# A change to a kernel

A Trainium2 kernel in raw Bass. Each change is traced through the code before it is run; then its result is given, and at the end why.

## The inputs

From the reference program:

~~~python
D_MODEL = 1024
BATCH = 1
SEQ = 256
DEPTH = 2
CHUNK = 64
Q_BLOCK = 128
A_HEADS = 8
A_HEAD_DIM = 64
A_WIDTH = A_HEADS * A_HEAD_DIM
IDX_HEADS = 8
IDX_DIM = 64
TOPK_MAX = 256
B_WIDTH = 512
B_GROUPS = 8
SHORT_CONV = 3
C_WIDTH = 512
POOL_WINDOWS = (2, 4, 8, 16)
C_GROUPS = len(POOL_WINDOWS)
C_GROUP_DIM = C_WIDTH // C_GROUPS
D_HEADS = 8
D_NOPE = 64
D_ROPE = 32
D_V = 64
Q_LORA = 384
KV_LORA = 256
ROPE_BASE = 10000.0
D_FF = 2816
FFN_CONV = 3
LN_EPS = 1e-5
RMS_EPS = 1e-6
DN_ALPHA = (2 * DEPTH) ** 0.25
DN_BETA = (8 * DEPTH) ** -0.25
NEG = -1e30
EVEN_SIZES = (A_WIDTH, A_WIDTH, A_WIDTH, IDX_HEADS * IDX_DIM, IDX_DIM, IDX_HEADS,
              B_WIDTH, B_WIDTH, B_WIDTH)
EVEN_IN = sum(EVEN_SIZES)
EVEN_OUT = A_WIDTH + B_WIDTH
ODD_SIZES = (C_WIDTH, Q_LORA, KV_LORA, D_ROPE)
ODD_IN = sum(ODD_SIZES)
ODD_OUT = C_WIDTH + D_HEADS * D_V
N_EVEN = (DEPTH + 1) // 2
N_ODD = DEPTH // 2
DEPTH_2 = 1
HEAD_DIM = 64
N_HEADS_SB = 8
N_HEADS_FOX = 8
N_HEADS_MOBA = 8
def setup_inputs(seed=0):
    out = dict(first_inputs(seed))
    for name, value in second_inputs(seed + 1).items():
        if name != "x":
            out[name + "_2"] = value
    return out
def setup_inputs(seed=0):
    import zlib
    import numpy as np
    out = dict(_drawn_inputs(seed))
    spreads = {}
    factors = {'ada_b': 3.943,
     'ln_mix_g': 3.239,
     'ln_mix_b': 2.726,
     'ln_ffn_g': 3.396,
     'ln_ffn_b': 3.044,
     'q_norm_g': 8.0,
     'w_uq': 3.067,
     'kv_norm_g': 8.0,
     'norm_mix_2': 4.403,
     'norm_mlp_2': 9.459,
     'norm_final_2': 7.376}
    for name, (base, spread) in spreads.items():
        noise = np.random.default_rng([zlib.crc32(name.encode()), seed]).standard_normal(out[name].shape)
        drawn = base * np.exp(spread * noise) if base else spread * noise
        out[name] = __import__('jax').numpy.asarray(drawn.astype(out[name].dtype))
    for name, factor in factors.items():
        out[name] = (out[name] * factor).astype(out[name].dtype)
    return out
~~~

## The kernel

This version passes the check below. Parts that the changes do not touch are left out, as marked.

~~~python
from contextlib import ExitStack
import numpy as np
import concourse.bass as bass
from concourse import mybir
ALU = mybir.AluOpType
ACT = mybir.ActivationFunctionType
AX = mybir.AxisListType
F32 = mybir.dt.float32
F32R = mybir.dt.float32r
P = 128
S = 256
TT = S // P
D = 1024
KD = D // P
# ... lines 15 to 38 left out
UC = 256
CHUNKW = KD * UC
AC = 512
# ... lines 42 to 80 left out
N_KEPT = N_CONST - len(WINDOWS) * N_BAND
DSA, MLA, FOX, MOBA = range(4)
ATT_SET = {DSA: 0, MLA: 0, FOX: 0, MOBA: 1}
def build(nc, W, consts, out):
# ... lines 85 to 88 left out
    def slot(g):
        return CHUNKW // 2 * (g // 2 % 2) if units[g]["width"] <= CHUNKW // 2 and units[g]["name"] != "ffn2" else 0
# ... lines 91 to 99 left out
    G_QI = [unit("qi", ev_in, 1536 + UC * j, UC, KD) for j in range(2)]
# ... lines 101 to 151 left out
    def turn(name, bank):
        filled[bank] += name[0] != "pv" and not (name[0] == "acc" and name[2] == 3)
        turns[name] = (bank, used[bank], filled[bank])
        used[bank] += 1
    def att_turns(a):
        for h in range(HEADS):
            turn(("score", a, h), h % 4)
            turn(("tr", a, h), h % 4)
            if h % 2 == 0:
# ... lines 161 to 167 stand in the diff
    def ffn_turns(f):
        for i in range(4):
            turn(("acc", f, i), i)
    ht_turns(0)
    for h in range(HEADS):
        turn(("idx", h), h % 4)
    turn("wi", 6)
    att_turns(DSA)
    for half in range(2):
# ... lines 177 to 182 left out
    for half in range(2):
# ... lines 184 to 211 left out
    with ctx:
        def sb(name, shape, dt=F32):
            return ctx.enter_context(nc.sbuf_tensor(name, shape, dt))
        def sem(name):
            return ctx.enter_context(nc.semaphore(name))
        raw = [sb(f"raw{i}", [P, CHUNKW]) for i in range(2)]
        uh = [sb(f"unit_hi{i}", [P, CHUNKW], F32R) for i in range(2)]
        ul = [sb(f"unit_lo{i}", [P, CHUNKW], F32R) for i in range(2)]
        rawd = [sb(f"raw_down{i}", [P, D]) for i in range(2)]
        down = sb("down", [P, 2, 2, D], F32R)
        accg = sb("accg", [P, 6 * D])
        x = sb("x", [P, TT, D])
        hh = sb("h_hi", [P, KD, S], F32R)
        hl = sb("h_lo", [P, KD, S], F32R)
        hf = sb("h_full", [P, KD, S])
# ... lines 227 to 230 left out
        cst = sb("consts", [P, N_KEPT])
        work = sb("work", [P, 3072])
        grow = sb("gate_rows", [P, 2, D])
# ... lines 234 to 237 left out
        ident, ones = C("ident"), C("ones")
        ada = [att[:, 1, 0:CHUNKW], ada1[:, :], att[:, 0, 0:CHUNKW], accg[:, 4 * D:4 * D + CHUNKW]]
# ... lines 240 to 252 left out
        stage = [work[:, P * i:P * (i + 1)] for i in range(4)]
# ... lines 254 to 261 left out
        modT = cols[:, 37:37 + 64].rearrange("p (l j) -> p l j", l=2)
        conv_w = [cols[:, 112:112 + 132], cols[:, 244:244 + 132]]
        cond = cols[:, 440:448]
# ... lines 265 to 316 left out
        bank = [ctx.enter_context(nc.psum_tensor(f"bank{i}", [P, 512], F32)) for i in range(8)]
        bank_full = [sem(f"bank_full{i}") for i in range(8)]
# ... lines 319 to 323 left out
        hi_up, lo_up, hi_dn, lo_dn = sem("hi_up"), sem("lo_up"), sem("hi_dn"), sem("lo_dn")
# ... lines 325 to 330 left out
        mod_done, mod_row, gate_rows = sem("mod_done"), sem("mod_row"), sem("gate_rows")
        row_ready, h_hi, x_scaled, x_ready = (sem(n) for n in ("row_ready", "h_hi", "x_scaled", "x_ready"))
        h_lo_pool, h_lo_dve = sem("h_lo_pool"), sem("h_lo_dve")
# ... lines 334 to 349 left out
        def full(eng, name):
            b, _, k = turns[name]
            eng.wait_ge(bank_full[b], k)
            return bank[b]
        def evacuated(eng, name):
            b, k, _ = turns[name]
            eng.wait_ge(bank_free[b], k + 1)
        def free(name):
            return bank_free[turns[name][0]]
        def unit_full(eng, g):
            eng.wait_ge(bank_full[4 + g % 2], g // 2 + 1)
# ... lines 361 to 365 left out
        class Chain:
            def __init__(self, eng, semaphore):
                self.eng, self.sem, self.base, self.k = eng, semaphore, 0, 0
            def mark(self, ins):
                self.k += 1
                ins.then_inc(self.sem, 1)
                return self.k
# ... lines 373 to 382 left out
        def highs(n, kt):
            return kt // 2 + 1 if n == 0 else 4 + KD * (n - 1) + kt + 1
# ... lines 385 to 388 left out
        def halves(units_, counts):
            parts = iter([(g, part) for g in units_ for part in range(2)])
            return [[next(parts) for _ in range(n)] for n in counts]
        FILL = {DSA: halves(G_CX + G_BG, (3, 1, 2, 1, 2, 1, 1, 1)),
                MLA: [[(g, 1) for g in G_KN[1:] + G_VV], [], [(G_OO[0], (0, 1))], [], [(G_OO[0], (2, 3))], [(G_OO[0], (4,))], [], [(G_OO[0], (5,))]],
                FOX: halves(G_QKV[MOBA], (3, 1, 2, 1, 2, 1, 1, 1)), MOBA: halves(G_QKVS, (3, 1, 2, 1, 2, 1, 1, 1)),
                "stick": halves(G_GATE[:10], (3, 2, 3, 2, 3, 2, 3, 2))}
# ... lines 396 to 401 stand in the diff
        SUM_IDX = 8
        SUM_ATT = [9, 10, 11, 12]
        SUM_EVEN = [13, 14, 15]
        MOD_FFN = 16
        SUM_AFTER = [MOD_FFN + NB_FF, MOD_FFN + NB_FF + 1]
        MOD_FFN1 = MOD_FFN + NB_FF + 2
        def half_at(a):
            a += 2 * len(MOD_PE) if a >= MOD_START else 0
            return a // (2 * MOD_BLOCKS), a // 2 % MOD_BLOCKS, a % 2
        def block_at(layer, j):
            i = (j + 2 * layer) % MOD_BLOCKS if layer or j < MOD_BLOCKS - 2 else j - (MOD_BLOCKS - 2)
            return slice(AC * i, AC * (i + 1))
        def summed(eng, layer, j):
            n = 2 * (MOD_BLOCKS * layer + j + 1)
            eng.wait_ge(ada_acc, n if n <= MOD_START else n - 2 * len(MOD_PE))
        block = ctx.enter_context(nc.Block())
# ... lines 418 to 428 left out
        for layer in range(2):
# ... lines 430 to 436 left out
        def load_gates(eng, layer, w):
            eng.dma_start(grow[:, w, :], W["ada_b"][layer:layer + 1, (3 * w + 2) * D:(3 * w + 3) * D]
                          .partition_broadcast(P)).then_inc(grow_in[layer], 16)
        @block.sync
        def _(sp_):
            def load_unit(g):
                u, s, at, landed = units[g], g % 2, slot(g), raw_in[landing(g)]
                if before(g) >= 0:
                    sp_.wait_ge(lo_up, before(g) + 1)
                if u["kind"] == "pair":
                    dst = raw[s][:, :].rearrange("p (t a n) -> p t a n", t=KD, a=2)
                    for a in range(2):
                        src = u["src"][:, u["c0"][a]:u["c0"][a] + P].rearrange("(t p) n -> p t n", p=P)
                        sp_.dma_start(dst[:, :, a, :], src).then_inc(landed, 16)
                elif u["kind"] == "heads":
                    nkt, n = u["nkt"], u["n"]
                    for t in range(nkt):
                        dst = raw[s][:, at + t * n:at + (t + 1) * n].rearrange("p (h c) -> p h c", h=u["nh"])
                        src = u["src"][t * P:(t + 1) * P, u["h0"]:u["h0"] + u["nh"], u["c0"]:u["c0"] + u["hc"]]
                        sp_.dma_start(dst, src).then_inc(landed, 16)
                else:
                    nkt, n = u["nkt"], u["n"]
                    dst = raw[s][:, at:at + nkt * n].rearrange("p (t n) -> p t n", t=nkt)
                    src = u["src"][:, u["c0"]:u["c0"] + n].rearrange("(t p) n -> p t n", p=P)
                    m = nkt // 2
                    for a, b in ((0, m), (m, nkt)):
                        sp_.dma_start(dst[:, a:b, :], src[:, a:b, :]).then_inc(landed, 16)
# ... lines 464 to 469 left out
            def load_ada(a):
                s = a % 2
                if a >= 2:
                    sp_.wait_ge(ada_acc, a - 1)
                sp_.dma_start(ada[s].rearrange("p (t n) -> p t n", t=KD // 2), ada_half(a)).then_inc(ada_in[s], 16)
            sp_.dma_start(stage_c, W["c"].rearrange("a (b n) -> (a b) n", n=P)).then_inc(c_in, 16)
            i0, i1 = CONST_AT["ident"][0], CONST_AT["ones"][1]
            sp_.dma_start(cst[:, i0:i1], consts[:, i0:i1]).then_inc(c_in, 16)
# ... lines 478 to 487 stand in the diff
                     G_QKV[DSA][4]: SUM_ATT[1]}
            for g in range(G_KI, G_EO[-1] + 1):
                load_unit(g)
                if g in early:
                    load_ada(early[g])
                if g == G_QKV[DSA][1]:
                    i1 = CONST_AT["ones"][1]
                    sp_.dma_start(cst[:, i1:], consts[:, i1:N_KEPT]).then_inc(const_in, 16)
            for k in range(2):
                load_unit(FFN_G0[0] + k)
            def load_up(f, b, i, k):
                g0 = FFN_G0[f]
                s, u = (g0 + k) % 2, units[g0]
                sp_.wait_ge(lo_up, b + (g0 - 1))
# ... lines 502 to 559 left out
        def _(pool):
            def lo_unit(g):
# ... lines 562 to 565 left out
                nc.gpsimd.tensor_tensor(ul[g % 2][:, w], raw[g % 2][:, w], uh[g % 2][:, w].bitcast(F32),
                                        ALU.subtract).then_inc(lo_up, 1)
            def lo_down(d):
                pool.wait_ge(hi_dn, d + 1)
                s = d % 2
                nc.gpsimd.tensor_tensor(down[:, s, 1, :], rawd[s][:, :], down[:, s, 0, :].bitcast(F32),
                                        ALU.subtract).then_inc(lo_dn, 1)
            def power(n, src, w, eps):
                pool.wait_ge(var_ready, n + 1)
                nc.gpsimd.tensor_scalar(rstd[:, 0:w], src, eps, None, ALU.add).then_inc(pool_chain, 1)
                pool.wait_ge(pool_chain, n + 2)
                nc.gpsimd.tensor_tensor(rstd[:, 0:w], rstd[:, 0:w], half_neg[:, 0:w], ALU.pow).then_inc(rstd_ready, 1)
            def h_low(n):
                for q in range(3):
                    evacuated(pool, ("ht", n, q))
                    pool.wait_ge(h_hi, highs(n, 2 * q + 1))
# ... lines 582 to 584 left out
            def ffn(f):
# ... lines 586 to 588 left out
                def body(i, k):
# ... lines 590 to 592 left out
                    nc.gpsimd.tensor_tensor(ul[s][:, 0:w], raw[s][:, 0:w], uh[s][:, 0:w].bitcast(F32),
                                            ALU.subtract).then_inc(lo_up, 1)
                    pool.wait_ge(hi_dn, b + (d0 + 2))
                    nc.gpsimd.tensor_tensor(down[:, 1 - k, 1, :], rawd[1 - k][:, :], down[:, 1 - k, 0, :].bitcast(F32),
                                            ALU.subtract).then_inc(lo_dn, 1)
# ... lines 598 to 638 left out
        def _(act):
            link = Chain(act, act_chain)
            def hi_unit(g):
                if g >= NU:
                    return
                s, w = g % 2, slice(slot(g), slot(g) + units[g]["width"])
                act.wait_ge(raw_in[landing(g)], raw_need[g])
                if before(g) >= 0:
                    act.wait_ge(bank_full[4 + s], before(g) // 2 + 1)
                nc.scalar.activation(uh[s][:, w], raw[s][:, w], ACT.Copy).then_inc(hi_up, 1)
            def hi_down(d):
                s = d % 2
                act.wait_ge(rawd_in[s], 16 * (d // 2 + 1))
                if d >= 2:
                    act.wait_ge(down_done, d - 1)
# ... lines 654 to 677 stand in the diff
                        evacuated(act, ("ht", n, q))
                    for i in range(2):
                        kt = 2 * q + i
                        dst, src = hh[:, kt, :], o[:, S * i:S * (i + 1)]
                        if shift is None:
                            ins = nc.scalar.activation(dst, src, ACT.Copy, scale=scale[:, kt:kt + 1])
                        else:
# ... lines 685 to 690 stand in the diff
                                     ).then_inc(unit_free(g), 1)
                if then:
                    hi_unit(g + 2)
            def evac_qkv(g, a, j):
                evac(g, qT(a)[:, 2 * j:2 * j + 2, :] if j < 2 else kT(a)[:, 2 * j - 4:2 * j - 2, :] if j < 4
                     else vv(a)[:, :, UC * (j - 4):UC * (j - 3)], SCALE if j < 2 else 1.0)
            def other(g):
                unit_full(act, g)
                hi_unit(g + 2)
# ... lines 700 to 706 left out
            def evac_pt(a, h):
# ... lines 708 to 710 left out
                nc.scalar.activation(PT[h % 2], b[:, 0:384], ACT.Copy).then_inc(free(("tr", a, h)), 1)
            def out_high(a, p):
                act.wait_ge(pv_done, att_count(a, 2 * p + 1))
                b = bank[turns["pv", a, p][0]]
                nc.scalar.activation(ATT_OUT[a][0][:, p, :], b[:, 0:256], ACT.Copy).then_inc(o_hi, 1)
            def attention(a, filler):
                first = list(DONE[a][0])
# ... lines 718 to 740 left out
            def ffn(f, after_blocks=None):
                g0, d0, nb = FFN_G0[f], FFN_D0[f], FFN_NB[f]
                w = units[g0]["width"]
                half = units[g0]["kind"] == "pair"
                act0 = sum(FFN_NB[:f])
                hi_down(d0)
                def body(i, k, fixed):
                    b, s = 2 * i + k, (g0 + k) % 2
                    prod = bank[6][:, S * k:S * (k + 1)]
                    def act_high():
                        nc.scalar.activation(acth[k], prod, ACT.Copy).then_inc(act_hi, 1)
                    act.wait_ge(bank_full[4 + s], i + ((g0 + k) // 2 + 1))
                    if half:
                        cw = conv_w[f]
                        nc.scalar.activation(fv[k], bank[4 + s][:, 0:256], ACT.Copy,
                                             scale=cw[:, bass.ds(b + 2 * 44, 1)])
                        nc.scalar.activation(fg[k], bank[4 + s][:, 256:512], ACT.Copy,
                                             scale=cw[:, bass.ds(b + (2 * 44 + 22), 1)]).then_inc(tap_done, 1)
# ... lines 759 to 767 left out
                    else:
                        act.wait_ge(raw_in[s], i * 32 + (raw_need[g0 + k] + 32))
                        nc.scalar.activation(uh[s][:, 0:w], raw[s][:, 0:w], ACT.Copy).then_inc(hi_up, 1)
# ... lines 771 to 787 left out
                    else:
                        act.wait_ge(rawd_in[1 - k], i * 16 + (16 * ((d0 + k + 1) // 2) + 16))
                        act.wait_ge(down_done, b + d0)
                        nc.scalar.activation(down[:, 1 - k, 0, :], rawd[1 - k][:, :], ACT.Copy).then_inc(hi_dn, 1)
# ... lines 792 to 796 left out
                with act.Fori(peeled, nb // 2 - 1) as i:
                    for k in range(2):
                        body(i, k, False)
                for k in range(2):
                    body(nb // 2 - 1, k, True)
# ... lines 802 to 813 stand in the diff
            nc.scalar.activation(wiT, b[64:72, 0:256], ACT.Copy, scale=IDX_SCALE).then_inc(wi_rows, 1)
            nc.scalar.activation(kiT[0:64, :], b[0:64, 0:256], ACT.Copy)
            nc.scalar.activation(kiT[64:128, :], b[64:128, 256:512], ACT.Copy).then_inc(unit_free(G_KI), 1)
            hi_unit(G_KI + 2)
            b = full(act, "wi")
            nc.scalar.activation(wi, b[:, 0:16], ACT.Copy).then_inc(free("wi"), 1)
# ... lines 820 to 827 left out
            def cg(g):
# ... lines 829 to 831 left out
                nc.scalar.activation(cgb[i % 2], b[:, 0:256], ACT.Copy).then_inc(cg_ready, 1)
# ... lines 833 to 839 left out
            def load_sum(a):
                act.wait_ge(ada_acc, a - 1)
                act.dma_start(ada[a % 2].rearrange("p (t n) -> p t n", t=KD // 2), ada_half(a)).then_inc(ada_in[a % 2], 16)
# ... lines 843 to 858 left out
            def next_rows(layer):
                act.wait_ge(x_ready, TT * (1 + 2 * layer))
# ... lines 861 to 867 left out
            for g in G_Z:
                n = units[g]["n"]
                b = unit_full(act, g)
                nc.scalar.activation(zrow[:, :, at:at + n], b[:, 0:2 * n].rearrange("p (t n) -> p t n", t=TT),
                                     ACT.Copy).then_inc(unit_free(g), 1)
# ... lines 873 to 887 left out
            for tt in range(TT):
                nc.scalar.activation(latn[:, tt, 0:Q_LORA], zrow[:, tt, 0:Q_LORA], ACT.Copy, scale=rstd[:, tt:tt + 1])
                ins = nc.scalar.activation(latn[:, tt, Q_LORA:640], zrow[:, tt, Q_LORA:640], ACT.Copy,
                                           scale=rstd[:, 2 + tt:3 + tt])
# ... lines 892 to 915 left out
            for i in range(2):
                b = full(act, f"mix{i}")
                for j in range(2):
                    kt = 2 * i + j
                    ins = nc.scalar.activation(yh[:, kt, :], b[:, S * j:S * (j + 1)], ACT.Copy,
                                               scale=pool_scale[:, kt:kt + 1])
# ... lines 922 to 977 left out
            for c in range(4):
# ... lines 979 to 986 left out
                nc.scalar.activation(hh[:, 2 * c:2 * c + 2, :], bank[4 + g % 2][:, :].rearrange("p (k t) -> p k t", k=2),
                                     ACT.Copy).then_inc(mix_hi, 1)
# ... lines 989 to 994 left out
        def _(pe):
            def begin(name):
                b, k, _ = turns[name]
                if k:
                    pe.wait_ge(bank_free[b], k)
                return bank[b]
            def done(ins, name):
                ins.then_inc(bank_full[turns[name][0]], 1)
# ... lines 1003 to 1006 left out
            def unit_begin(g):
                pe.wait_ge(hi_up, g + 1)
                if g >= 2:
                    pe.wait_ge(bank_free[4 + g % 2], g // 2)
                return bank[4 + g % 2]
            def unit_cols(g, mh, ml, blocks=(0, P), ready=None, part=None):
                o = bank[4 + g % 2] if part else unit_begin(g)
                s, n = g % 2, units[g].get("n", UC)
                nkt = units[g].get("nkt", KD)
                for i, c in enumerate(blocks):
                    if part not in (None, i):
                        continue
                    for kt in range(nkt):
                        if ready and i == 0:
                            pe.wait_ge(*ready(kt))
                        a = slice(slot(g) + kt * n + c, slot(g) + kt * n + c + P)
                        if i == 0:
                            nc.tensor.matmul(o[:, 0:S], uh[s][:, a], mh[:, kt, :], start=kt == 0, stop=False)
                            nc.tensor.matmul(o[:, 0:S], uh[s][:, a], ml[:, kt, :], start=False, stop=False)
                        else:
                            mm = product(o[:, S * i:S * (i + 1)], uh[s][:, a], ul[s][:, a], mh[:, kt, :], ml[:, kt, :],
                                         kt == 0, kt == nkt - 1)
                    if i == 0:
                        pe.wait_ge(lo_up, g + 1)
                        for kt in range(nkt):
                            a = slice(slot(g) + kt * n + c, slot(g) + kt * n + c + P)
                            mm = nc.tensor.matmul(o[:, 0:S], ul[s][:, a], mh[:, kt, :], start=False, stop=kt == nkt - 1)
                if part != 0:
                    mm.then_inc(bank_full[4 + s], 1)
            def unit_rows(g, sth, stl, ready=None, order=None, part=None):
# ... lines 1037 to 1039 left out
                for tt in range(TT):
# ... lines 1041 to 1052 left out
                    if tt == 0:
                        pe.wait_ge(lo_up, g + 1)
# ... lines 1055 to 1057 left out
                if part != 0:
                    mm.then_inc(bank_full[4 + s], 1)
            def second_unit(g, rows=False):
                o, s, w = unit_begin(g), g % 2, units[g].get("n", UC)
                for weight in (uh, ul):
                    if weight is ul:
                        pe.wait_ge(lo_up, g + 1)
                    for i in range(2):
                        c = o[:, w * i:w * (i + 1)] if rows else o[:, S * i:S * (i + 1)]
                        for kt in range(KD):
                            a = slot(g) + kt * w
                            for h in (hh, hl) if weight is uh else (hh,):
                                first, last = kt == 0 and i == 0 and h is hh and weight is uh, weight is ul and kt == KD - 1
                                if rows:
                                    mm = nc.tensor.matmul(c, h[:, kt, P * i:P * (i + 1)], weight[s][:, a:a + w], start=first, stop=last and i == 1)
                                else:
                                    mm = nc.tensor.matmul(c, weight[s][:, a + P * i:a + P * (i + 1)], h[:, kt, :], start=first, stop=last and i == 1)
                mm.then_inc(bank_full[4 + s], 1)
            def keep_warm(n):
                for _ in range(n):
                    nc.tensor.matmul(bank[6][:, :], ident, cst[:, 0:512], start=True, stop=True)
            def h_low_ready(n, kt):
                q = kt // 2
                if n == 0:
                    pe.wait_ge(h_lo_dve, q + 1)
                elif q < 3:
                    pe.wait_ge(h_lo_pool, 3 * (n - 1) + q + 1)
                else:
                    pe.wait_ge(h_lo_dve, 4 + n)
            def first_units(n, gs, rows=False, low_last=False):
                parts = []
                for g in gs:
                    o, w = unit_begin(g), units[g].get("n", UC)
                    for i in range(TT if rows else w // P):
                        parts.append((g, o[:, w * i:w * (i + 1)] if rows else o[:, S * i:S * (i + 1)], w, i))
                if not low_last:
                    for g in gs:
                        pe.wait_ge(lo_up, g + 1)
                def multiply(part, kt, weight, h, start=False, stop=False):
                    g, o, w, i = part
                    a = slot(g) + kt * w
                    if rows:
                        return nc.tensor.matmul(o, h[:, kt, P * i:P * (i + 1)], weight[g % 2][:, a:a + w], start=start, stop=stop)
                    return nc.tensor.matmul(o, weight[g % 2][:, a + P * i:a + P * (i + 1)], h[:, kt, :], start=start, stop=stop)
                def final(part, mm):
                    g, _, w, i = part
                    if i == (TT if rows else w // P) - 1:
                        mm.then_inc(bank_full[4 + g % 2], 1)
                def ends(part):
                    return part[3] == (TT if rows else part[2] // P) - 1
                for kt in range(KD):
                    pe.wait_ge(h_hi, highs(n, kt))
                    for part in parts:
                        multiply(part, kt, uh, hh, start=kt == 0 and part[3] == 0)
                        if not low_last:
                            multiply(part, kt, ul, hh)
                for g in gs:
                    for kt in range(KD):
                        h_low_ready(n, kt)
                        for part in parts:
                            if part[0] != g:
                                continue
                            last = kt == KD - 1 and not low_last
                            mm = multiply(part, kt, uh, hl, stop=last and ends(part))
                            if last:
                                final(part, mm)
                if low_last:
                    for g in gs:
                        pe.wait_ge(lo_up, g + 1)
                    for kt in range(KD):
                        for part in parts:
                            mm = multiply(part, kt, ul, hh, stop=kt == KD - 1 and ends(part))
                            if kt == KD - 1:
                                final(part, mm)
            def transpose_rows(n, src, ready=None):
                o = [begin(("ht", n, q)) for q in range(4)]
                for tt in range(TT):
                    if ready is not None:
                        pe.wait_ge(row_ready, ready + tt)
                    for kt in range(KD):
                        c = S * (kt % 2) + P * tt
                        mm = nc.tensor.transpose(o[kt // 2][:, c:c + P], src[:, tt, P * kt:P * (kt + 1)], ident)
                        if tt == 1 and kt % 2 == 1:
                            done(mm, ("ht", n, kt // 2))
            def mod_columns(layer, parts, first=True, js=range(16)):
                name = ("modc", layer, parts[0])
                o = begin(name) if first else bank[turns[name][0]]
# ... lines 1145 to 1158 stand in the diff
            def mod_half(e):
                i, s = e // 2, e % 2
# ... lines 1161 to 1167 stand in the diff
                for half in range(2):
                    g = FFN_G0[f] + NB_FF - 2 + half
                    unit_evacuated(pe, g)
                    nc.tensor.matmul(bank[4 + g % 2][:, :], ones, accg[:, block_at(f, MOD_BLOCKS - 2 + half)],
                                     start=True, stop=True).then_inc(gate_rows, 1)
            def mod_rows(layer, w):
                for half in range(2):
                    block = 6 * w + 4 + half
# ... lines 1176 to 1235 left out
            def ffn(f):
# ... lines 1237 to 1239 left out
                def up(i, k):
                    b, s = 2 * i + k, (g0 + k) % 2
                    pe.wait_ge(lo_up, b + (g0 + 1))
# ... lines 1243 to 1247 left out
                    mm.then_inc(bank_full[4 + s], 1)
# ... lines 1249 to 1273 left out
                if f < 2:
                    late_rows(f)
                downward(nb // 2 - 1, 1, False, True)
            pe.wait_ge(c_in, 32)
            o = begin("cond")
# ... lines 1279 to 1298 stand in the diff
            o = begin("wi")
            for tt in range(TT):
                mm = nc.tensor.transpose(o[:, 8 * tt:8 * tt + 8], wiT[:, P * tt:P * (tt + 1)], ident[64:72, 64:72])
            done(mm, "wi")
            for g in (G_QI[1], G_KI):
# ... lines 1304 to 1325 left out
            def even_ready(kt):
# ... lines 1327 to 1329 left out
                b, k, _ = turns["pv", DSA, kt]
# ... lines 1331 to 1509 left out
        def _(dve):
# ... lines 1511 to 1517 left out
            def modulation_half(a, acc):
                s, cols_ = a % 2, block_at(*half_at(a)[:2])
                dve.wait_ge(ada_in[s], 16 * (a // 2 + 1))
                if a:
                    dve.wait_ge(ada_acc, a)
                for q in range(KD // 2):
                    ins = modulation_add(s, KD // 2 * s + q, q, acc, accg[:, cols_])
                    if q < KD // 2 - 1:
                        link(ins)
                ins.then_inc(ada_acc, 1)
            X_READY = (0, 1, 2)
            def mod_columns(layer, parts, norm=None):
                name = ("modc", layer, parts[0])
                o = full(dve, name)
                for i, part in enumerate(parts):
                    sh, sc = (modT[:, layer, 16 * part + 8 * k:16 * part + 8 * k + 8] for k in range(2))
                    link(V.scalar_tensor_tensor(sc, o[:, 16 * i + 8:16 * i + 16], 1.0, sc, ALU.add, ALU.add))
                    ins = V.tensor_tensor(sh, o[:, 16 * i:16 * i + 8], sh, ALU.add)
                    if part != parts[-1] or norm:
                        link.mark(ins)
                if norm:
                    kind, of = norm
                    gain, shift = (ln_cols[:, kind + k, of, :] for k in range(2))
                    link(V.tensor_tensor(fold, shift, sc, ALU.mult))
                    V.tensor_tensor(sc, sc, gain, ALU.mult)
                    ins = V.tensor_tensor(sh, sh, fold, ALU.add)
                ins.then_inc(free(name), 1)
                evacuated(dve, name)
            def mod_rows(layer, w):
                dve.wait_ge(grow_in[layer], 32 if layer == 0 else 16 * (1 + w))
                for half in range(2):
                    name = ("modr", layer, w, half)
                    o, c = full(dve, name), slice(512 * half, 512 * (half + 1))
                    V.scalar_tensor_tensor(grow[:, w, c], o[:, :], 1.0, grow[:, w, c], ALU.add, ALU.add
                                           ).then_inc(free(name), 1)
                for half in range(2):
                    evacuated(dve, ("modr", layer, w, half))
            def h_columns(n, scale, shift):
                def whole(q):
                    o = full(dve, ("ht", n, q))
                    for i in range(2):
                        kt = 2 * q + i
                        dst, src = hf[:, kt, :], o[:, S * i:S * (i + 1)]
                        if shift is None:
                            ins = V.tensor_scalar(dst, src, scale[:, kt:kt + 1], None, ALU.mult)
                        else:
                            ins = V.tensor_scalar(dst, src, scale[:, kt:kt + 1], shift[:, kt:kt + 1], ALU.mult, ALU.add)
# ... lines 1565 to 1580 stand in the diff
                link(V.bn_aggr(mv[:, tt, :], bnst[:, tt, 0:6 * chunks]))
            def layer_norm(n, rows):
                dve.wait_ge(ln_in, 32 * (rows + 1))
                dve.wait_ge(var_ready, n + 1)
                for tt in range(TT):
                    ins = V.scalar_tensor_tensor(x[:, tt, :], x[:, tt, :], mv[:, tt, 0:1], lnrow[:, 0, :],
                                                 ALU.subtract, ALU.mult)
# ... lines 1588 to 1592 left out
                for tt in range(TT):
                    V.scalar_tensor_tensor(x[:, tt, :], x[:, tt, :], rstd[:, tt:tt + 1], lnrow[:, 1, :],
                                           ALU.mult, ALU.add).then_inc(row_ready, 1)
# ... lines 1596 to 1602 left out
            def restore_rows(n, rows, passes=range(4)):
                for i in passes:
# ... lines 1605 to 1608 left out
                    tt, shift = i % 2, i // 2
                    if shift:
                        dve.wait_ge(x_scaled, TT * X_READY.index(rows) + tt + 1)
                    V.tensor_tensor(x[:, tt, :], x[:, tt, :], lnrow[:, shift, :], (ALU.mult, ALU.add)[shift]
                                    ).then_inc((x_scaled, x_ready)[shift], 1)
                if passes[-1] == 3:
                    dve.wait_ge(x_ready, TT * (X_READY.index(rows) + 1))
# ... lines 1616 to 1647 left out
            def normalize(a, h):
# ... lines 1649 to 1654 left out
                V.tensor_scalar(t[:, P:P + S], o[:, P:P + S], srec[:, h, 1:2], None, ALU.mult
                                ).then_inc(free(("score", a, h)), 1)
            def out_low(a, p):
                dve.wait_ge(o_hi, 4 * ATT_N[a] + p + 1)
                hi, lo = ATT_OUT[a]
                V.tensor_tensor(lo[:, p, :], bank[turns["pv", a, p][0]][:, 0:S], hi[:, p, :].bitcast(F32), ALU.subtract
                                ).then_inc(free(("pv", a, p)), 1)
# ... lines 1662 to 1702 left out
            def ffn(f, after_block=None):
                g0, d0, nb = FFN_G0[f], FFN_D0[f], FFN_NB[f]
                half = units[g0]["kind"] == "pair"
                act0 = sum(FFN_NB[:f])
                mod0 = (MOD_FFN, MOD_FFN1, 0)[f]
                def body(i, k, mod):
# ... lines 1709 to 1741 left out
                    V.tensor_tensor(actl[k], prod, acth[k].bitcast(F32), ALU.subtract).then_inc(act_lo, 1)
# ... lines 1743 to 1772 left out
                mark = gated(0) if f < 2 else None
                for j, (tt, i) in enumerate(chunks):
                    c, o = slice(512 * i, 512 * (i + 1)), bank[j]
                    if f < 2:
                        after = gated(j + 1) if j < 3 else None
                        link.need(mark)
                        V.scalar_tensor_tensor(x[:, tt, c], x[:, tt, c], ALPHA, o[:, :], ALU.mult, ALU.add
                                               ).then_inc(free(("acc", f, j)), 1)
                        mark = after
                    else:
# ... lines 1783 to 1786 left out
                        V.tensor_tensor(x[:, tt, c], x[:, tt, c], o[:, :], ALU.add).then_inc(free(("acc", f, j)), 1)
# ... lines 1788 to 1793 left out
                else:
                    link(ins)
                    rms_variance()
            dve.wait_ge(cond_exp, 1)
            link(V.tensor_scalar(cond, cond, 1.0, None, ALU.add))
# ... lines 1799 to 1806 stand in the diff
            link(V.tensor_copy(conv_w[1][:, 0:P], o[:, 2 * P:3 * P]))
            link(V.tensor_copy(conv_w[0][:, P:132], o[:, 3 * P:3 * P + 4]))
# ... lines 1809 to 1817 stand in the diff
            for h in range(HEADS):
                dve.wait_ge(idx_relu, h + 1)
                r = bank[turns["idx", h][0]]
                if h:
                    evacuated(dve, ("idx", h - 1))
# ... lines 1823 to 1828 left out
                ins.then_inc(free(("idx", h)), 1)
# ... lines 1830 to 1856 left out
            def gate(i):
# ... lines 1858 to 1863 left out
                V.tensor_tensor(yl[:, 4 + 2 * i:6 + 2 * i, :], o, yh[:, 4 + 2 * i:6 + 2 * i, :].bitcast(F32),
                                ALU.subtract).then_inc(unit_free(g), 1)
# ... lines 1866 to 1890 left out
            V.tensor_scalar(var[:, 2:4], sqs[:, 2:4], 1.0 / KV_LORA, RMS_EPS, ALU.mult, ALU.add).then_inc(var_ready, 1)
# ... lines 1892 to 2008 left out
def kernel(**inputs):
# ... lines 2010 to 2018 left out
    consts = nc.dram_tensor("shape_constants", (P, N_CONST), F32, kind="ExternalInput").ap()
# ... lines 2020 to 2023 left out
~~~

## The check

Each version is built for the chip and then run in the instruction-level simulator with its race detector on. The run must end, and the outputs must be finite and agree with the reference within bounds. A version can fail by a data race, a semaphore race, a deadlock, NaN or inf, wrong values, a read of memory that it has not written, or a refusal by the build. The simulator fills memory that was never written with NaN and refuses most reads of bytes that still belong to an earlier tile.

## Change 1, to the kernel above

~~~diff
--- before.py
+++ after.py
@@ -161,7 +161,8 @@
                 turn(("pv", a, h // 2), 6 if a == DSA else 6 + h // 2 % 2)
     turn("cond", 6)
     turn("stage", 6)
-    turn(("modc", 0, 0), 6)
+    for half in range(2):
+        turn(("first", half), 7)
     def ht_turns(n):
         for q in range(4):
             turn(("ht", n, q), q)
@@ -396,6 +397,7 @@
         DONE = {a: [[g for g, part in fill if part == 1] for fill in f] for a, f in FILL.items()}
         DONE_EARLY = {MLA: {1: 2}}
         MOD_PE = (2, 3)
+        MOD_BANK = (4, 6)
         MOD_START = 2 * MOD_PE[0]
         SUM_FIRST = [4, 5]
         SUM_EARLY = [6, 7]
@@ -478,10 +480,10 @@
             for a in range(MOD_START):
                 load_ada(a)
                 load_mod(a)
-                if a == MOD_START - 2:
+                if a == MOD_START // 2 - 1:
                     sp_.dma_start(x[:, :, :], W["x"][0].rearrange("(t p) n -> p t n", p=P)).then_inc(x_in, 16)
-            for g in range(2):
-                load_unit(g)
+                    for g in range(2):
+                        load_unit(g)
             for a in SUM_FIRST:
                 load_ada(a)
             early = {G_KI: SUM_EARLY[0], G_QKV[DSA][0]: SUM_EARLY[1], G_QKV[DSA][2]: SUM_IDX, G_QKV[DSA][3]: SUM_ATT[0],
@@ -654,24 +656,6 @@
                 nc.scalar.activation(down[:, s, 0, :], rawd[s][:, :], ACT.Copy).then_inc(hi_dn, 1)
             def h_high(n, columns, scale, shift):
                 evacuated(act, columns)
-                if n == 0:
-                    def whole(q):
-                        o = full(act, ("ht", n, q))
-                        for kt in (2 * q, 2 * q + 1):
-                            ins = nc.scalar.activation(hf[:, kt, :], o[:, S * (kt % 2):S * (kt % 2 + 1)], ACT.Identity,
-                                                       scale=scale[:, kt:kt + 1], bias=shift[:, kt:kt + 1])
-                        ins.then_inc(free(("ht", n, q)), 1)
-                    def high(q):
-                        evacuated(act, ("ht", n, q))
-                        k = slice(2 * q, 2 * q + 2)
-                        nc.scalar.activation(hh[:, k, :], hf[:, k, :], ACT.Copy).then_inc(h_hi, 1)
-                    whole(1)
-                    high(0)
-                    high(1)
-                    whole(3)
-                    high(2)
-                    high(3)
-                    return
                 for q in range(4):
                     o = full(act, ("ht", n, q))
                     if q % 2:
@@ -685,6 +669,18 @@
                             ins = nc.scalar.activation(dst, src, ACT.Identity, scale=scale[:, kt:kt + 1],
                                                        bias=shift[:, kt:kt + 1])
                         ins.then_inc(h_hi, 1)
+            def first_high(half):
+                evacuated(act, ("first", half))
+                q = 2 * half + 1
+                o = full(act, ("ht", 0, q))
+                for kt in (2 * q, 2 * q + 1):
+                    ins = nc.scalar.activation(hf[:, kt, :], o[:, S * (kt % 2):S * (kt % 2 + 1)], ACT.Identity,
+                                               scale=modT[:, 0, 8 + kt:9 + kt], bias=modT[:, 0, kt:kt + 1])
+                ins.then_inc(free(("ht", 0, q)), 1)
+                for q in (2 * half, 2 * half + 1):
+                    evacuated(act, ("ht", 0, q))
+                    k = slice(2 * q, 2 * q + 2)
+                    nc.scalar.activation(hh[:, k, :], hf[:, k, :], ACT.Copy).then_inc(h_hi, 1)
             def evac(g, dst, scale=1.0, then=True):
                 b = unit_full(act, g)
                 nc.scalar.activation(dst, b[:, :].rearrange("p (k t) -> p k t", k=2), ACT.Copy, scale=scale
@@ -802,12 +798,11 @@
             b = full(act, "cond")
             nc.scalar.activation(cond, b[:, 0:KD], ACT.Exp, scale=-1.0).then_inc(cond_exp, 1)
             for i, j in enumerate(MOD_PE):
-                if i == 1:
-                    hi_unit(0)
                 act.wait_ge(mod_done, 2 * i + 2)
-                nc.scalar.activation(accg[0:1, AC * j:AC * (j + 1)], bank[4 + i][0:1, :], ACT.Copy).then_inc(mod_row, 1)
-            h_high(0, ("modc", 0, 0), modT[:, 0, 8:16], modT[:, 0, 0:8])
-            hi_unit(1)
+                nc.scalar.activation(accg[0:1, AC * j:AC * (j + 1)], bank[MOD_BANK[i]][0:1, :], ACT.Copy).then_inc(mod_row, 1)
+                first_high(i)
+                for g in range(2) if i == 0 else ():
+                    hi_unit(g)
             for j in range(2):
                 evac(G_QI[j], qiT[:, 2 * j:2 * j + 2, :])
             b = unit_full(act, G_KI)
@@ -1145,14 +1140,10 @@
                 for i, part in enumerate(parts):
                     for j in js:
                         block = 6 * part + j // 4
-                        k = P
-                        if (layer, part) == (0, 0) and block in MOD_PE:
-                            k = 1
-                            pe.wait_ge(mod_row, MOD_PE.index(block) + 1)
-                        elif j % 4 == 0:
+                        if j % 4 == 0:
                             summed(pe, layer, block)
                         c = block_at(layer, block).start + P * (j % 4)
-                        mm = nc.tensor.matmul(o[:, 16 * i + j:16 * i + j + 1], accg[0:k, c:c + P], ones[0:k, 0:1],
+                        mm = nc.tensor.matmul(o[:, 16 * i + j:16 * i + j + 1], accg[:, c:c + P], ones[:, 0:1],
                                               start=True, stop=True)
                 if j == 15:
                     done(mm, name)
@@ -1161,7 +1152,7 @@
                 pe.wait_ge(mod_in[s], 16 * (i + 1))
                 for q in range(KD // 2):
                     kt = KD // 2 * s + q
-                    mm = nc.tensor.matmul(bank[4 + i][0:1, :], cond[:, kt:kt + 1], ada[2 + s][:, AC * q:AC * (q + 1)],
+                    mm = nc.tensor.matmul(bank[MOD_BANK[i]][0:1, :], cond[:, kt:kt + 1], ada[2 + s][:, AC * q:AC * (q + 1)],
                                           start=kt == 0, stop=kt == KD - 1)
                 mm.then_inc(mod_done, 1)
             def late_rows(f):
@@ -1279,20 +1270,61 @@
             mm = nc.tensor.transpose(o[:, 0:KD], stage_c, ident[0:KD, 0:KD])
             done(mm, "cond")
             evacuated(pe, "cond")
-            for half in range(3):
-                mod_half(half)
+            mod_half(0)
             pe.wait_ge(stage_in, 16 * len(STAGED))
             o = begin("stage")
             for i, n in enumerate((PCOLS, P, P, 72)):
                 mm = nc.tensor.transpose(o[:, P * i:P * i + n], stage[i][0:n, :], ident[0:n, 0:n])
             done(mm, "stage")
+            mod_half(1)
             pe.wait_ge(x_in, 16)
             transpose_rows(0, x)
-            mod_columns(0, (0,), js=[0, 1, 2, 3, 8, 9, 10, 11])
+            def first_columns(half):
+                o = begin(("first", half))
+                summed(pe, 0, half)
+                for j in range(4):
+                    c = block_at(0, half).start + P * j
+                    nc.tensor.matmul(o[:, j:j + 1], accg[:, c:c + P], ones[:, 0:1], start=True, stop=True)
+                pe.wait_ge(mod_row, half + 1)
+                for j in range(4):
+                    c = block_at(0, MOD_PE[half]).start + P * j
+                    mm = nc.tensor.matmul(o[:, 4 + j:5 + j], accg[0:1, c:c + P], ones[0:1, 0:1], start=True, stop=True)
+                done(mm, ("first", half))
+            def start_products(g, kt, weight, h, stop=False):
+                o, s = bank[4 + g % 2], g % 2
+                for i in range(2):
+                    a = slice(slot(g) + kt * UC + P * i, slot(g) + kt * UC + P * i + P)
+                    mm = nc.tensor.matmul(o[:, S * i:S * (i + 1)], weight[s][:, a], h[:, kt, :],
+                                          start=kt == 0 and i == 0 and weight is uh and h is hh, stop=stop and i == 1)
+                return mm
+            first_columns(0)
+            for g in G_QI:
+                unit_begin(g)
+                for kt in range(4):
+                    pe.wait_ge(h_hi, highs(0, kt))
+                    start_products(g, kt, uh, hh)
+                for kt in range(4):
+                    h_low_ready(0, kt)
+                    start_products(g, kt, uh, hl)
+                pe.wait_ge(lo_up, g + 1)
+                for kt in range(4):
+                    start_products(g, kt, ul, hh)
+            evacuated(pe, "stage")
+            mod_half(2)
+            for _ in range(4):
+                nc.tensor.matmul(bank[0][:, :], ident, x[:, 0, 0:512], start=True, stop=True)
             mod_half(3)
-            mod_columns(0, (0,), first=False, js=[4, 5, 6, 7, 12, 13, 14, 15])
-            first_units(0, G_QI[:1], low_last=True)
-            unit_cols(G_QI[1], hh, hl)
+            first_columns(1)
+            for kt in range(4, KD):
+                pe.wait_ge(h_hi, highs(0, kt))
+                for g in G_QI:
+                    start_products(g, kt, uh, hh)
+                    start_products(g, kt, ul, hh)
+            for g in G_QI:
+                for kt in range(4, KD):
+                    h_low_ready(0, kt)
+                    mm = start_products(g, kt, uh, hl, kt == KD - 1)
+                mm.then_inc(bank_full[4 + g % 2], 1)
             unit_cols(G_KI, hh, hl, blocks=(64, 0))
             unit_cols(G_QKV[DSA][0], hh, hl)
             pe.wait_ge(wi_rows, 1)
@@ -1565,16 +1597,14 @@
                         if i == 0:
                             link.mark(ins)
                     ins.then_inc(free(("ht", n, q)), 1)
-                for q in (0, 2) if n == 0 else (1, 0, 3, 2):
-                    if n and q % 2 == 0:
+                for q in (1, 0, 3, 2):
+                    if q % 2 == 0:
                         dve.wait_ge(h_hi, highs(n, 2 * q + 1))
                     whole(q)
-                for q in range(4) if n == 0 else (3,):
-                    evacuated(dve, ("ht", n, q))
-                    dve.wait_ge(h_hi, highs(n, 2 * q + 1))
-                    k = slice(2 * q, 2 * q + 2)
-                    V.tensor_tensor(hl[:, k, :], hf[:, k, :], hh[:, k, :].bitcast(F32), ALU.subtract
-                                    ).then_inc(h_lo_dve, 1)
+                evacuated(dve, ("ht", n, 3))
+                dve.wait_ge(h_hi, highs(n, 7))
+                V.tensor_tensor(hl[:, 6:8, :], hf[:, 6:8, :], hh[:, 6:8, :].bitcast(F32), ALU.subtract
+                                ).then_inc(h_lo_dve, 1)
             def chunk_statistics(tt, i, n):
                 return V.bn_stats(bnst[:, tt, 6 * i:6 * i + 6], x[:, tt, n * i:n * (i + 1)])
             def aggregate(tt, chunks):
@@ -1799,8 +1829,29 @@
             link(V.reciprocal(cond, cond))
             V.tensor_tensor(cond, bank[turns["cond"][0]][:, 0:KD], cond, ALU.mult).then_inc(free("cond"), 1)
             evacuated(dve, "cond")
-            for a in range(MOD_START - 1):
-                modulation_half(a, bank[7][:, :])
+            def first_columns(half):
+                o = full(dve, ("first", half))
+                sh, sc = (modT[:, 0, 8 * k + 4 * half:8 * k + 4 * half + 4] for k in range(2))
+                link(V.scalar_tensor_tensor(sc, o[:, 4:8], 1.0, sc, ALU.add, ALU.add))
+                V.tensor_tensor(sh, o[:, 0:4], sh, ALU.add).then_inc(free(("first", half)), 1)
+                evacuated(dve, ("first", half))
+            def first_rows(half):
+                q = 2 * half
+                o = full(dve, ("ht", 0, q))
+                for kt in (2 * q, 2 * q + 1):
+                    ins = V.tensor_scalar(hf[:, kt, :], o[:, S * (kt % 2):S * (kt % 2 + 1)], modT[:, 0, 8 + kt:9 + kt],
+                                          modT[:, 0, kt:kt + 1], ALU.mult, ALU.add)
+                    if kt == 2 * q:
+                        link.mark(ins)
+                ins.then_inc(free(("ht", 0, q)), 1)
+                for q in (2 * half, 2 * half + 1):
+                    evacuated(dve, ("ht", 0, q))
+                    dve.wait_ge(h_hi, q + 1)
+                    k = slice(2 * q, 2 * q + 2)
+                    V.tensor_tensor(hl[:, k, :], hf[:, k, :], hh[:, k, :].bitcast(F32), ALU.subtract
+                                    ).then_inc(h_lo_dve, 1)
+            first_acc = grow[:, 0, 0:AC]
+            modulation_half(0, first_acc)
             o = full(dve, "stage")
             link(V.tensor_copy(cols[:, 0:PCOLS], o[:, 0:PCOLS]))
             link(V.tensor_copy(conv_w[0][:, 0:P], o[:, P:2 * P]))
@@ -1809,9 +1860,12 @@
             link(V.tensor_copy(conv_w[1][:, P:132], o[:, 3 * P + 4:3 * P + 8]))
             V.tensor_copy(cols[:, 448:512], o[:, 3 * P + 8:3 * P + 72]).then_inc(free("stage"), 1)
             evacuated(dve, "stage")
-            modulation_half(MOD_START - 1, bank[7][:, :])
-            mod_columns(0, (0,))
-            h_columns(0, modT[:, 0, 8:16], modT[:, 0, 0:8])
+            modulation_half(1, first_acc)
+            for half in range(2):
+                for a in range(2, MOD_START) if half else ():
+                    modulation_half(a, first_acc)
+                first_columns(half)
+                first_rows(half)
             for a in SUM_FIRST + SUM_EARLY:
                 modulation_half(a, bank[7][:, :])
             evacuated(dve, "wi")
~~~

### Trace

1. The hunks, in order.
- Turns: `("modc", 0, 0)` on bank 6 goes; `("first", 0)` and `("first", 1)` come on bank 7.
- `MOD_BANK = (4, 6)` replaces the implicit banks 4 and 5.
- Sync queue: the `x` load and `load_unit(0)`, `load_unit(1)` move to after a=1.
- ACT `h_high` loses its n==0 branch; `first_high(half)` appears, touching banks 0-3, `hf`, `hh`, `h_hi`.
- ACT main: `hi_unit(0)` and `hi_unit(1)` now follow `first_high(0)`.
- PE `mod_columns` loses the K=1 case; `mod_half` uses `MOD_BANK`.
- PE main: split first columns (bank 7), QI products in two halves (banks 4, 5), four extra matmuls into bank 0.
- DVE `h_columns` loses n==0; `first_columns` and `first_rows` appear; the first accumulator becomes `grow[:, 0, 0:AC]` instead of bank 7.

2. Turn counts. Bank 6 now gives cond k=0, fill 1; stage k=1, fill 2; `wi` k=2, fill 3. Bank 7 gives first(0) k=0, fill 1 and first(1) k=1, fill 2. Every wait goes through `turns`, so later numbers shift together. The printed users of `("modc", 0, 0)` on PE, ACT and DVE all go too. Closed.

3. Bank 4. `mod_half(0)` and `mod_half(1)` write row 0, and `mod_done` reaches 2. ACT waits 2*0+2 = 2, copies to `accg[0:1, 1024:1536]` and increments `mod_row`. Could unit 0 overwrite row 0 before that read? PE executes `pe.wait_ge(mod_row, half + 1)` with 1 in `first_columns(0)`, before `unit_begin(0)`. Closed.

4. Bank 6. The stage transposes are read by DVE copies, the last incrementing `free("stage")`. PE waits `evacuated(pe, "stage")`, that is `bank_free[6] >= 2`, before `mod_half(2)`. ACT reads row 0 after `mod_done >= 4`; PE waits `mod_row >= 2` in `first_columns(1)`, well before `begin("wi")`. The start at kt=0 clears the old written bits, as the PSUM page of the Trainium skill describes. Closed.

5. Bank 7. For half 0, PE waits `ada_acc >= 2`, writes columns 0:4 from accg block 0 and 4:8 from block 2, row 0 only. The weights are `accg[0:1, c:c + P]` against `ones[0:1, 0:1]`, K=1, legal. Each matmul has start=True; clearing the bits keeps the data of the other columns, and nothing accumulates. `done` makes `bank_full[7]` 1. DVE waits 1, adds into `modT`, increments `free`. For half 1, `begin` waits `bank_free[7] >= 1` before overwriting. The later DVE accumulation in bank 7 for `SUM_FIRST` follows `evacuated(dve, ("first", 1))`. No PE write and DVE access overlap.

6. Indices. Blocks 0 and 1 hold shift columns 0..511 and 512..1023; blocks 2 and 3 hold scale. Half 1 writes `modT[:, 0, 4:8]` and `modT[:, 0, 12:16]`, exactly what q=2,3 (kt 4..7) read. The staged bias in `modT` is copied first with `link(V.tensor_copy(cols[:, 0:PCOLS], ...))`. The scale addition is linked, the shift addition carries `free`, and DVE waits `evacuated`, so neither DVE nor ACT reads a stale scalar.

7. Row halves. DVE takes q=0 and 2, ACT q=1 and 3. Half 0: ACT writes `hf[2:4]`, frees bank 1, waits bank 0 free from DVE, writes `hh[0:2]` (`h_hi`=1), waits its own bank 1 increment, writes `hh[2:4]` (2). DVE waits `q + 1` = 1 then 2 and makes `h_lo_dve` 1 and 2. Half 1 gives 3 and 4. `highs(0, kt)` = kt//2+1 agrees: kt=3 needs 2, kt=7 needs 4.

8. QI products. Start is True only at kt=0, i=0, `uh`, `hh`; it clears the whole bank on all four quadrants. The i=1 region then overwrites with clear bits and later accumulates, an idiom the PSUM page of the Trainium skill permits for disjoint columns of one bank. For kt 0..3 the terms are uh·hh, uh·hl, ul·hh; for kt 4..7 uh·hh, ul·hh, uh·hl: all 24 kt-terms per column half, once each. `lo_up` g+1 was waited in the first half. The last product has kt=7 and i=1, stops, and increments `bank_full[4 + g % 2]` to 1, which `unit_full` expects. Interleaved matmuls go to banks 6, 0 and 7, so no start there clears banks 4 or 5. Closed.

9. The four matmuls into bank 0. Does any engine still read ht(0, 0)? DVE is its reader and frees it; ACT waits on that before `h_hi` = 1; PE waited `h_hi >= 1` at kt=0. Ordered. The next owner, idx(0), is written by the same queue later, and nobody reads the filler. `x` landed by `x_in`, and `ident` and `x` are both F32.

10. Deadlock over all queues. SP: loads 0 and 1, x, units 0 and 1 need no printed consumer wait; `load_ada(2)` needs `ada_acc` 1, `load_ada(3)` needs 2. DVE gives 1 after cond and 2 after stage. PE reaches stage after `mod_half(0)`, whose load comes first. PE `first_columns(0)` needs DVE halves 0, 1 and ACT's first copy, all upstream. DVE then needs bank 7 and ACT's `h_hi` 1, 2; ACT needs bank 7 free and bank 0 free, given before DVE waits on `h_hi`. ACT then runs `hi_unit(0)` and `hi_unit(1)`, whose loads no longer sit behind a=3. PE's first half of QI needs these and the pool's lows. DVE halves 2 and 3 follow `first_rows(0)` without needing QI. PE `mod_half(2)` and `mod_half(3)` then release ACT's second trip. The body of `load_mod` is left out; its reuse of two buffers needs at most the consumption of halves 0 and 1, both earlier on PE. No cycle appears.

11. Earlier DMA targets. `raw` is its own allocation, and the only wait in `load_unit` stands under `if before(g) >= 0`, which does not hold for units 0 and 1. `x` is its own allocation. Where `stage_c` lies is left out; no printed line puts it in either. `uh` slot 0 and 1 have no earlier owner printed.

12. The accumulator in `grow[:, 0, 0:AC]`. It is SBUF F32, legal for DVE, and half 0 writes as it did into bank 7; a=1 and a=3 finish into accg blocks 0 and 1, and `ada_acc` orders the reuse. Can the gate-row DMA of layer 0 land on these bytes meanwhile? `load_gates` writes `grow[:, w, :]`, and DVE later waits `grow_in[0] >= 32`. Its call for layer 0 is left out. The printed SP sequence up to the first FFN units has no such call, and ACT main opens at `b = full(act, "cond")` without one. A call at the head of the pool queue would race; a later one behind attention work would not. This stays open on the printed lines.

13. Later h groups: `for q in (1, 0, 3, 2)` and the single q=3 low match the old n≥1 path, with `highs(n, 7)` equal to the old `highs(n, 2*3+1)`. Closed.

14. Weighing. Semaphore counts, banks, written bits and indices all agree, and no cycle exists. The riskiest new access is the accumulator in `grow`, whose only rival writer is `load_gates` at an unprinted place; if it is issued at the start, a data race is the first failure. Within the printed lines, the nearest risk, the bank 0 filler, is closed by `pe.wait_ge(h_hi, highs(0, kt))`. The forecast is a pass.

Verdict before the run: it passes the check (chance of passing: 74 in 100).

### Result

The version passed the check. It also gave the right result on a Trainium2 chip.

## Why change 1 passed

A near version read memory that it had not written, or went out of bounds:

~~~text
RuntimeError: Attempt to read data for sbuf tensor consts (id: 24) accessed memory that's partially uninitialized
~~~

From that version to this one:

~~~diff
--- before.py
+++ after.py
@@ -1069,7 +1069,7 @@
                                     mm = nc.tensor.matmul(c, weight[s][:, a + P * i:a + P * (i + 1)], h[:, kt, :], start=first, stop=last and i == 1)
                 mm.then_inc(bank_full[4 + s], 1)
-            def keep_warm(n, b=6):
+            def keep_warm(n):
                 for _ in range(n):
-                    nc.tensor.matmul(bank[b][:, :], ident, cst[:, 0:512], start=True, stop=True)
+                    nc.tensor.matmul(bank[6][:, :], ident, cst[:, 0:512], start=True, stop=True)
             def h_low_ready(n, kt):
                 q = kt // 2
@@ -1312,5 +1312,6 @@
             evacuated(pe, "stage")
             mod_half(2)
-            keep_warm(4, 0)
+            for _ in range(4):
+                nc.tensor.matmul(bank[0][:, :], ident, x[:, 0, 0:512], start=True, stop=True)
             mod_half(3)
             first_columns(1)
~~~

The easiest place to break is the filler between `mod_half(2)` and `mod_half(3)`: four matmuls whose result nobody reads, but whose operands must still have been written.

The near version ran `keep_warm(4, 0)`, which streams `cst[:, 0:512]`. At that point PE has printed waits on `c_in` and `x_in`, none on `const_in`. `c_in` covers only `cst[:, i0:i1]`, from `ident` to `ones`; the rest, `cst[:, i1:]`, is a later load on the sync queue, after `load_unit(G_QKV[DSA][1])`, and signals `const_in`. The message names `consts` as "partially uninitialized", and the two versions differ only in that operand and the helper's bank argument, so the cause is the tail of the 512 columns.

This version streams `x[:, 0, 0:512]` instead. One DMA fills all of `x` and increments `x_in`, and `pe.wait_ge(x_in, 16)` stands before `transpose_rows(0, x)`, earlier on the same queue. The weights, `ident`, are covered by `pe.wait_ge(c_in, 32)`.

The output is safe too: bank 0's transposed rows were evacuated before `h_hi` reached 1, which PE awaited in the first QI half. The rule, that a matmul's operands need written bytes, comes from the check and the message.

The trace in hindsight. Step 9 decided it: it closed the filler's operand with "`x` landed by `x_in`" and its bank with the `h_hi` wait. It did not consider the `consts` operand of the near version, and step 14 ranked the `grow` accumulator as the riskiest access. Rechecked: `ada_acc` waits 1 and 2, `mod_done` 2 and 4, 8 × 3 = 24 terms per column half, `h_hi` 1 to 4.

Steps 10, 11 and 12 rested partly on left-out lines: `load_mod`, the place of `stage_c`, and the layer 0 call of `load_gates`. The simulator pass settles that no deadlock and no detected race arose there in that run; the chip run gave the right result, but alone does not prove the ordering.

To carry over. When a matmul is added only to fill time on the tensor engine, check that every column of its operands has landed under a semaphore already awaited there, especially where a constants buffer is loaded in two parts.
